# A change to a kernel

A Trainium2 kernel in raw Bass. Each change is traced through the code before it is run; then its result is given, and at the end why.

## The inputs

From the reference program:

~~~python
D_MODEL = 2048
BATCH = 1
SEQ = 256
DEPTH = 2
EPS = 1e-6
NEG = -1e30
QB = 128
MLA_HEADS = 8
MLA_Q_RANK = 384
MLA_KV_RANK = 128
MLA_NOPE = 64
MLA_ROPE = 32
MLA_V = 64
MLA_QK = MLA_NOPE + MLA_ROPE
ROPE_THETA = 10000.0
DIL_HEADS = 12
DIL_HD = 64
DIL_W = DIL_HEADS * DIL_HD
DIL_PATTERNS = ((128, 1), (512, 4), (2048, 16))
N_BUCKETS = 32
BUCKET_MAX_DIST = 1024
ML_HEADS = 4
ML_HD = 192
ML_W = ML_HEADS * ML_HD
ML_CONV = 5
ML_CHUNK = 128
ML_F_BIAS_LO = 3.0
ML_F_BIAS_HI = 6.0
N_GROUPS = 4
EXPERTS_PER_GROUP = 4
N_EXPERTS = N_GROUPS * EXPERTS_PER_GROUP
MOE_TOPK = 2
D_EXPERT = 512
IN_SIZES = (MLA_Q_RANK, MLA_KV_RANK, MLA_ROPE, DIL_W, DIL_W, DIL_W, ML_W, ML_W, ML_W, 4 * ML_HEADS)
C_IN = sum(IN_SIZES)
D_MIX = MLA_HEADS * MLA_V + DIL_W + ML_W
kernel_name = 'hybrid_mla_dilated_mlstm_hmoe_encoder'
~~~

The reference program's inputs, by name, type and shape:

~~~text
x: float32 [1, 256, 2048]
positions: int32 [1, 256]
rel_bias: float32 [32, 12]
norm_mix: float32 [2, 2048]
w_in: float32 [2, 2048, 5168]
mla_norm_cq: float32 [2, 384]
mla_w_uq: float32 [2, 384, 768]
mla_norm_ckv: float32 [2, 128]
mla_w_ukv: float32 [2, 128, 1024]
mla_q_norm: float32 [2, 96]
mla_k_norm: float32 [2, 96]
dil_q_norm: float32 [2, 64]
dil_k_norm: float32 [2, 64]
ml_conv_w: float32 [2, 5, 768]
ml_conv_b: float32 [2, 768]
ml_w_q: float32 [2, 4, 192, 192]
ml_w_k: float32 [2, 4, 192, 192]
ml_gate_bias: float32 [2, 2, 2, 4]
ml_out_norm: float32 [2, 768]
w_out: float32 [2, 2048, 2048]
norm_ffn: float32 [2, 2048]
router_group_w: float32 [2, 2048, 4]
router_group_b: float32 [2, 4]
router_expert_w: float32 [2, 2048, 16]
router_expert_b: float32 [2, 16]
moe_w_gate: float32 [2, 16, 2048, 512]
moe_w_up: float32 [2, 16, 2048, 512]
moe_w_down: float32 [2, 16, 512, 2048]
~~~

## The kernel

This version passes the check below. Parts that the changes do not touch are left out, as marked.

~~~python
from contextlib import ExitStack
import numpy as np
import concourse.bass as bass
from concourse import mybir
F32 = mybir.dt.float32
I32 = mybir.dt.int32
ALU = mybir.AluOpType
ACT = mybir.ActivationFunctionType
AX = mybir.AxisListType.X
P = 128
S = 256
NT = S // P
D = 2048
KT = D // P
DEPTH = 2
EPS = 1e-6
NEG = -1e30
H_A, QR, KVR, NOPE, ROPE, DV_A = 8, 384, 128, 64, 32, 64
QK_A = NOPE + ROPE
HALF = ROPE // 2
ROPE_THETA = 10000.0
H_D, HD_D = 12, 64
# ... lines 23 to 25 left out
H_M, HD_M, TAPS = 4, 192, 5
W_M = H_M * HD_M
CB = HD_M // 2
NCB = W_M // CB
# ... lines 30 to 32 left out
NE_PAD = NE + 2
C_IN = QR + KVR + ROPE + 3 * W_D + 3 * W_M + 4 * H_M
# ... lines 35 to 38 left out
DQ = MG + 4 * H_M
# ... lines 40 to 42 left out
W_V = H_M * (HD_M + 1)
MO = MV + W_V
C_PR = MO + W_M
CH = 256
SLOT = KT * CH
NSLOT = 6
N_MAIN = (C_IN - D_DQ - 4 * H_M) // CH
N_SEQ = N_MAIN - W_M // CH
N_UB = W_M // P
UC = 2 * N_UB * HD_M
# ... lines 53 to 56 left out
R_MIX, R_FFN = 0, KT
# ... lines 58 to 65 left out
R_AQ, R_AK = 0, 1
N_ROW96 = R_AK + 1
MLA_AT = {4 + 2 * s: s for s in range(H_A // 2 + 3)}
# ... lines 69 to 74 stand in the diff
N_PAIR = N_SEQ // 2
HK = KT // 2
K_ID, K_FLIP, K_MASK = 0, P, 2 * P
# ... lines 78 to 111 left out
        self.n, self.at = n, {}
        self.count = {"pre": [0] * n, "layer": [0] * n}
        self.part = "pre"
    def once(self, name, r):
        c = self.count[self.part]
        self.at[name] = (self.part, r, c[r])
        c[r] += 1
    def where(self, name):
        return self.at[name][1]
    def before(self, name, l=0):
# ... lines 122 to 127 left out
def plan_banks():
# ... lines 129 to 138 left out
    for t in range(NT):
        for j in range(4):
            b.once(f"up{t}{j}", [4, 5, 6, 7, 2, 3, 4, 5][4 * t + j])
    b.once("mu2", 0)
    for d in range(2):
        b.once(f"rows{d}", 6 + d)
# ... lines 145 to 150 left out
                    b.once("gcols", 2)
                plan_step(b, at)
    for j in range(2 * N_PAIR, N_SEQ):
# ... lines 154 to 168 stand in the diff
    for j in range(N_OUT):
        b.once(f"ob{j}", j % 2)
    b.once("route", 5)
# ... lines 172 to 175 left out
    b.once("rank", 5)
# ... lines 177 to 199 left out
    if at in MLA_AT:
# ... lines 201 to 203 left out
def plan_attention(b, k, pairs, s):
# ... lines 205 to 209 left out
    if 2 <= s <= pairs + 1:
        for h in (2 * s - 4, 2 * s - 3):
            b.once(f"{k}p{h}", 6 + h % 2)
# ... lines 213 to 230 stand in the diff
IN_XN, IN_PR, IN_BIAS = NSLOT, NSLOT + 1, NSLOT + 2
SUMS_SLOT = 3
AFTER_SUMS = "A1"
def plan_slots():
# ... lines 235 to 238 left out
    for name in FRONT:
# ... lines 240 to 247 left out
        order.append(s)
        r.once(name, s)
        latest[s] = name
# ... lines 251 to 257 stand in the diff
    return r
# ... lines 259 to 265 stand in the diff
LAST_READER.update({f"{n}{j}_{i}": f"{n}_{i}" for n in ("g0", "u0", "g1", "u1") for j in range(2) for i in range(NE // 2)})
LAST_READER.update({f"dn{half}{j}_{i}": f"dy{2 * half + 1}_{i}" for half in range(2) for j in range(2) for i in range(NE // 2)})
class Steps:
# ... lines 269 to 275 left out
def build(nc, a, consts, onehot, lncount, out):
    with ExitStack() as ctx:
# ... lines 278 to 288 left out
        prob = sb("prob", [P, 2, 2, NT, S])
        probf = prob[:, :, :, :, :].rearrange("p a b t n -> p (a b t n)")
        neg_m = sb("neg_m", [H_M, 2, S])
# ... lines 292 to 296 left out
        par96 = sb("par96", [CB, DEPTH, N_ROW96])
        brow = sb("brow", [P, DEPTH, 4 * H_M + NG + NE])
# ... lines 299 to 306 left out
        gcol = sb("gcol", [P, 2, 2, NT, H_M])
# ... lines 308 to 313 left out
        ps = ctx.enter_context(nc.psum_tensor("ps", [P, 8, 512], F32))
# ... lines 315 to 327 left out
        at = KT * S
# ... lines 329 to 331 left out
        rank, picked, comb, seen = (routed[:, n * NT * NE_PAD:(n + 1) * NT * NE_PAD].rearrange("p (t e) -> p t e", t=NT) for n in range(4))
        iota = prf[:, at + 640:at + 640 + CAP]
        combB = prf[:, at + 1024:at + 1024 + NE * S].rearrange("p (e s) -> p e s", e=NE)
        Y = probf[0:2 * CAP, 0:D]
# ... lines 336 to 361 left out
        sg = scr[:, 2048:3072].rearrange("p (b n) -> p b n", b=2)
        xnf = XN[:, :, :].rearrange("p k s -> p (k s)")
# ... lines 364 to 370 stand in the diff
        fbias = probf[0:H_D, 6 * S:8 * S]
        spare = {IN_XN: xnf, IN_PR: prf[:, at + 1024:at + 1024 + SLOT],
# ... lines 373 to 381 left out
        def parts_of(h):
            lo, hi = h * HD_M, (h + 1) * HD_M
            return [(c, max(lo - c * P, 0), min(hi - c * P, P)) for c in range(lo // P, (hi - 1) // P + 1)]
        def grow(d, j):
# ... lines 386 to 388 left out
            return probf[0:H_M, at:at + S]
# ... lines 390 to 403 left out
        def after(name, l, j=0, i=None, stride=0):
            s, n = stages[name]
            return s, l * n + (j + 1) + (0 if i is None else i * stride)
        for name, n in (("sq", 4), ("sq_sum", 1), ("xg_even", KT // 2), ("xg_odd", KT // 2), ("rstd_x", 1), ("xn_n", 1), ("a_sums", 1), ("w_sums", 3 * N_PAIR), ("lat_std", 1), ("lat_n", 1),
                        ("a_roped", 1), ("a_sq", 1), ("a_ss", 1), ("a_std", 1), ("a_n", 1),
                        ("d_sq", 2), ("d_ss", 2), ("u_conv", 1), ("v_ones", 1), ("rb", 1), ("d_std", 1), ("d_n", 1), ("nmax", H_A), ("d_exp", H_D), ("p_scaled", H_A + H_D),
                        ("gate_b", 1), ("gate_ln", 2), ("rows_ready", 2), ("em_ready", 1), ("uc_ready", 1),
                        ("masked", H_M), ("r_ready", H_M), ("m_std", 1), ("o_gate", 1), ("y_ml", 1), ("w_rg", 1), ("sq2", N_OUT), ("acc2", N_OUT),
                        ("e_in", 2), ("e_exp", 2), ("picked", 1), ("flags", 1), ("gm", NE // 2), ("gw", NE // 2)):
            stage(name, n)
        def bank(name):
            return ps[:, BANKS.where(name), :]
        def ready(name, l=0):
            return psum_full[BANKS.where(name)], BANKS.before(name, l) + 1
        def freed(name, l=0):
            return psum_free[BANKS.where(name)], BANKS.before(name, l)
        def copied(name, l=0):
            return psum_free[BANKS.where(name)], BANKS.before(name, l) + 1
        def made(name):
            return psum_full[BANKS.where(name)], 1
        def read(name):
            return psum_free[BANKS.where(name)], 1
# ... lines 426 to 441 left out
        def loaded(name, l):
            s = SLOTS.where(name)
            return slot_full[s], 16 * (SLOTS.before(name, l) + 1)
# ... lines 445 to 511 left out
        def _(pool):
# ... lines 513 to 523 left out
            for l in range(DEPTH):
# ... lines 525 to 536 left out
                pool.wait_ge(*ready(LAST_READER[last], l))
# ... lines 538 to 540 left out
        def _(pe):
            def mm(o, lhsT, rhs, start=True, stop=True):
                return pe.matmul(o, lhsT, rhs, start=start, stop=stop, skip_group_check=True)
            pe.wait_ge(const_in, 16)
            pe.wait_ge(ones_set, 2)
            def project(name, l, w, t):
                if t == 0:
                    pe.wait_ge(*freed(name, l))
# ... lines 549 to 553 left out
                if t == NT - 1:
                    last.then_inc(*made(name))
            def attention(kind, pairs, s, l):
                if s >= 3:
                    u = s - 3
                    name = f"{kind}o{u}"
                    pe.wait_ge(*freed(name, l))
# ... lines 561 to 567 left out
                    last.then_inc(*made(name))
                if 1 <= s <= pairs:
                    u = s - 1
                    for j in range(2):
                        pe.wait_ge(*freed(f"{kind}s{2 * u + j}", l))
                        pe.wait_ge(*copied(f"{kind}t{u}{j if kind == 'a' else 0}", l))
                    for t in range(NT):
                        for j in range(2):
                            qk = qkT[0:QK_A, u % 2, j, :] if kind == "a" else qkT[j * HD_D:(j + 1) * HD_D, u % 2, 0, :]
                            last = mm(bank(f"{kind}s{2 * u + j}")[:, t * S:(t + 1) * S], qk[:, t * P:(t + 1) * P], qk[:, S:2 * S])
                            if t == NT - 1:
                                last.then_inc(*made(f"{kind}s{2 * u + j}"))
                if 2 <= s <= pairs + 1:
                    u = s - 2
                    for j in range(2):
                        h = 2 * u + j
                        name = f"{kind}p{h}"
                        pe.wait_ge(*freed(name, l))
                        pe.wait_ge(*after("p_scaled", l, h + (0 if kind == "a" else H_A)))
                        for kt in range(NT):
                            for t in range(NT):
                                last = pe.transpose(bank(name)[:, (kt * NT + t) * P:(kt * NT + t + 1) * P],
                                                    prob[:, u % 2, j, t, kt * P:(kt + 1) * P], ident)
                        last.then_inc(*made(name))
                if s < pairs and kind == "d":
                    pe.wait_ge(*freed(f"dt{s}0", l))
# ... lines 594 to 597 left out
                    last.then_inc(*made(f"dt{s}0"))
                if s < pairs and kind == "a":
                    for j in range(2):
                        name, h = f"at{s}{j}", 2 * s + j
                        pe.wait_ge(*freed(name, l))
# ... lines 603 to 606 left out
                        last.then_inc(*made(name))
            def project_u(m, l):
                name = f"mu{m}"
                w = slot(name).rearrange("p (k c) -> p k c", k=KT)
                pe.wait_ge(*loaded(name, l))
                pe.wait_ge(*freed(name, l))
                for b in range(2):
# ... lines 614 to 646 stand in the diff
                    name = f"n{g}{d}"
                    pe.wait_ge(*freed(name, l))
                    of = ((0, ((0, 0),)), (1, ((1, 0), (2, 1)))) if d == 0 else ((0, ((0, 0), (1, 1))), (1, ((2, 1),)))
                    for t, parts in of:
                        for j, (blk, s) in enumerate(parts):
                            c = MV + g * (HD_M + 1)
                            last = mm(bank(name)[:, t * S:t * S + HD_M + 1], decay[:, g % 2, d, blk * P:(blk + 1) * P],
                                      PR[:, s, c:c + HD_M + 1], j == 0, j == len(parts) - 1)
                    last.then_inc(*made(name))
            def mixed(l):
                pe.wait_ge(*after("y_ml", l))
                for j in range(5, KT // 2):
                    name = f"y{j}"
                    pe.wait_ge(*freed(name, l))
# ... lines 661 to 665 left out
                    last.then_inc(*made(name))
            def project_out(part, j, q, l):
                name, ks = f"o{part}{j}", (range(K_A) if part == "a" else range(K_A, KT))
                if q == 0:
                    pe.wait_ge(*freed(name, l))
                for n, k in enumerate(ks):
                    at = j * len(ks) + n
                    if q == 0 and (n == 0 or at % TILES == 0):
                        pe.wait_ge(*loaded(f"{part.upper()}{at // TILES}", l))
                    w = slot(f"{part.upper()}{at // TILES}")[:, at % TILES * CH:(at % TILES + 1) * CH]
                    last = mm(bank(name)[:, q * S:(q + 1) * S], w[:, q * P:(q + 1) * P], y_t(k), n == 0, n == len(ks) - 1)
                if q == 1:
                    last.then_inc(*made(name))
            for l in range(DEPTH):
                for j, (_, n) in enumerate(LAT):
                    pe.wait_ge(*loaded(f"c{j}", l))
                    for t in range(NT):
                        project(f"c{j}", l, slot(f"c{j}")[:, 0:KT * n].rearrange("p (k c) -> p k c", k=KT), t)
                        if j == 1 and t == 0:
                            pe.wait_ge(*freed("ssq", l))
                            pe.wait_ge(*after("sq_sum", l))
                            mm(bank("ssq")[:, 0:S], ones[:, 0:P], sq_sum)
                            for u in range(NT):
                                last = mm(bank("ssq")[:, S + u:S + u + 1], sq_sum[:, u * P:(u + 1) * P], ones[:, 0:1])
                            last.then_inc(*made("ssq"))
                if l == 0:
                    pe.wait_ge(bias_in, 48)
                    mm(bank("bias")[0:H_D, :], rb, oh).then_inc(*made("bias"))
                project_u(0, l)
                pe.wait_ge(*after("lat_n", l))
                for t in range(NT):
                    pe.wait_ge(*freed(f"lat{t}", l))
                    for k in range(4):
                        last = pe.transpose(bank(f"lat{t}")[:, k * P:(k + 1) * P], PR[:, t, k * P:(k + 1) * P], ident)
                    last.then_inc(*made(f"lat{t}"))
                project_u(1, l)
                pe.wait_ge(*loaded("up", l))
                pe.wait_ge(*copied("lat1", l))
                for t in range(NT):
                    for j in range(4):
                        name = f"up{t}{j}"
                        pe.wait_ge(*freed(name, l))
# ... lines 708 to 714 left out
                        last.then_inc(*made(name))
# ... lines 716 to 718 left out
                for d in range(2):
                    pe.wait_ge(*freed(f"rows{d}", l))
# ... lines 721 to 724 left out
                    last.then_inc(*made(f"rows{d}"))
                def main(j, t):
                    if t == 0:
                        pe.wait_ge(*loaded(f"m{j}", l))
                    project(f"m{j}", l, slot(f"m{j}").rearrange("p (k c) -> p k c", k=KT), t)
                def product(name, u):
# ... lines 731 to 736 left out
                    if name == "p1":
                        for j in range(2):
                            pe.wait_ge(*loaded(f"m{2 * u + j}", l))
# ... lines 740 to 744 left out
                    pe.wait_ge(*freed(name, l))
                    for k in range(HK):
                        last = mm(bank(name)[:, half * CH:(half + 1) * CH], lhs[:, k, :], rhs[:, k, :], first and k == 0, k == HK - 1)
                    last.then_inc(*made(name))
                def step(at):
                    if at == 3:
                        pe.wait_ge(*freed("gcols", l))
                        for d in range(2):
                            pe.wait_ge(*after("rows_ready", l, d))
                            for n in range(2):
                                for u in range(NT):
                                    c = ((n * 2 + d) * NT + u) * H_M
                                    last = mm(bank("gcols")[:, c:c + H_M], grow(d, (2, 4)[n])[:, u * P:(u + 1) * P], K[0:H_M, 0:H_M])
                        last.then_inc(*made("gcols"))
# ... lines 759 to 772 left out
                            step(4 * u + STEP_AFTER[name])
                for j in range(2 * N_PAIR, N_SEQ):
                    for t in range(NT):
# ... lines 776 to 781 stand in the diff
                    for q in range(2):
                        project_out("a", j, q, l)
                        if 2 * j + q in MLSTM_AT:
                            h = MLSTM_AT[2 * j + q]
                            if h == 1:
                                pe.wait_ge(*after("v_ones", l))
                                for u in range((N_SEQ - 6) // 2, (N_SEQ - 3) // 2):
                                    for name in ("c11", "p5", "c21", "c12"):
# ... lines 790 to 799 stand in the diff
                    pe.wait_ge(*copied(f"y{q}", l))
                def by_token(j):
                    t, g = j // (KT // 4), j % (KT // 4)
                    pe.wait_ge(*freed(f"xt{j}", l))
                    for q in range(4):
                        last = pe.transpose(bank(f"xt{j}")[:, q * P:(q + 1) * P], X[:, 4 * g + q, t * P:(t + 1) * P], ident)
                    last.then_inc(*made(f"xt{j}"))
                def route(j):
                    pe.wait_ge(*copied(f"ob{j}", l))
                    if j == 0:
                        pe.wait_ge(*after("w_rg", l))
                        pe.wait_ge(*freed("route", l))
                    n = P // GROUPS
                    for k in (2 * j, 2 * j + 1):
                        g = k % GROUPS
                        last = mm(bank("route")[g * n:(g + 1) * n, 0:S], w_rt[:, k, :], X[:, k, :], k < GROUPS, k >= KT - GROUPS)
                    if j == N_OUT - 1:
                        last.then_inc(*made("route"))
# ... lines 818 to 826 left out
                pe.wait_ge(*freed("ss2", l))
                pe.wait_ge(*after("acc2", l, N_OUT - 1))
                for t in range(NT):
                    for h in range(2):
                        last = mm(bank("ss2")[:, t:t + 1], sq_acc[:, h * S + t * P:h * S + (t + 1) * P], ones[:, 0:1], h == 0, h == 1)
                last.then_inc(*made("ss2"))
                pe.wait_ge(*freed("lg", l))
                pe.wait_ge(*copied("route", l))
                for t in range(NT):
                    last = mm(bank("lg")[:, t * P:t * P + NG + NE], part_lg[:, t * P:(t + 1) * P], K[:, K_SEL:K_SEL + NG + NE])
                last.then_inc(*made("lg"))
                for j in range(3, NT * KT // 4):
                    by_token(j)
                pe.wait_ge(*freed("rank", l))
# ... lines 841 to 846 left out
                mm(o[:, 2 * NE:3 * NE], ones[:, :], picked[:, 1, 0:NE], False, True).then_inc(*made("rank"))
                def gather(i):
                    pe.wait_ge(*after("gm", l, i))
                    for n in range(4):
                        name = f"gx{n}_{i}"
                        pe.wait_ge(*freed(name, l))
# ... lines 853 to 856 left out
                        last.then_inc(*made(name))
                def expert(n, i):
                    name = f"{n}_{i}"
                    w = [slot(f"{n}{j}_{i}").rearrange("p (k c) -> p k c", k=KT) for j in range(2)]
                    for j in range(2):
                        pe.wait_ge(*loaded(f"{n}{j}_{i}", l))
                    pe.wait_ge(*freed(name, l))
# ... lines 864 to 867 left out
                    last.then_inc(*made(name))
                def turn_h(half, i):
                    name = f"ht{half}_{i}"
                    pe.wait_ge(*copied(f"u{half}_{i}", l))
                    pe.wait_ge(*freed(name, l))
                    for q in range(2):
                        last = pe.transpose(bank(name)[:, q * 2 * CAP:(q + 1) * 2 * CAP], gated[:, (2 * half + q) * P:(2 * half + q + 1) * P], ident)
                    last.then_inc(*made(name))
                def scatter(i, ks):
                    for k in ks:
                        name = f"sc{k}_{i}"
                        pe.wait_ge(*freed(name, l))
                        for q in range(2):
                            last = mm(bank(name)[:, q * S:(q + 1) * S], Y[:, (2 * k + q) * P:(2 * k + q + 1) * P], Sw)
                        last.then_inc(*made(name))
# ... lines 883 to 889 left out
                for i in range(NE // 2):
# ... lines 891 to 905 left out
                    pe.wait_ge(*freed(f"sw_{i}", l))
# ... lines 907 to 909 left out
                    last.then_inc(*made(f"sw_{i}"))
                    for half in range(2):
                        pe.wait_ge(*copied(f"ht{half}_{i}", l))
                    for half in range(2):
                        w = [slot(f"dn{half}{j}_{i}").rearrange("p (k c) -> p k c", k=4) for j in range(2)]
                        for j in range(2):
                            pe.wait_ge(*loaded(f"dn{half}{j}_{i}", l))
                        for q in range(2):
                            name = f"dy{2 * half + q}_{i}"
                            pe.wait_ge(*freed(name, l))
# ... lines 920 to 923 left out
                            last.then_inc(*made(name))
# ... lines 925 to 970 left out
        def value_cuts(j):
            c, hi, cuts = j * CH, (j + 1) * CH, []
# ... lines 973 to 997 left out
        def _(dve):
# ... lines 999 to 1046 left out
            def convolve(j, l):
                s = j - TAPS // 2
                lo, hi = max(0, -s), S - max(0, s)
                if s == 0:
                    dve.wait_ge(*loaded("mw", l))
# ... lines 1052 to 1103 left out
            for l in range(DEPTH):
# ... lines 1105 to 1206 left out
                def weight_sum(n, u):
                    wa, wb = w_of(2 * u), w_of(2 * u + 1)
                    if n == 0:
                        for j in (2 * u, 2 * u + 1):
                            dve.wait_ge(*loaded(f"m{j}", l))
# ... lines 1212 to 1244 left out
                def evict(name, u):
# ... lines 1246 to 1253 left out
                    for lo, n, ca, cb in cells(u):
                        to, plus = {"p6": ((0, cb), (1, ca)), "w": ((1, cb), (1, ca)), "p5": ((1, cb), (1, cb)),
                                    "c21": ((1, ca), (1, ca)), "c12": ((0, cb), (0, cb))}[name]
                        ins = dve.tensor_tensor(PR[:, to[0], to[1]:to[1] + n], o[:, lo:lo + n], PR[:, plus[0], plus[1]:plus[1] + n], ALU.add)
                    ins.then_inc(*read(f"{name}_{u}"))
                def step(at):
# ... lines 1260 to 1268 left out
                    if at == 11:
# ... lines 1270 to 1272 left out
                        for n, lo in enumerate((DQ, DK)):
                            w = t_h(PR[:, :, lo:lo + W_D], H_D)
# ... lines 1275 to 1279 left out
                    if at == 15:
                        dve.tensor_copy(PR[:, :, MV + HD_M:MV + W_V:HD_M + 1], ones[:, 0:NT * H_M].rearrange("p (t h) -> p t h", t=NT)).then_inc(*signal("v_ones"))
# ... lines 1282 to 1293 left out
                            weight_sum(("p6", "w").index(name) + 2, u)
                        if name in STEP_AFTER:
                            step(4 * u + STEP_AFTER[name])
# ... lines 1297 to 1305 stand in the diff
                    for d in range(2):
                        for at, t, b in DIAGONAL[d]:
                            ins = dve.scalar_tensor_tensor(decay[:, h % 2, d, at:at + P], bank(f"w{h}")[:, d * S + t * P:d * S + (t + 1) * P],
                                                           gcol[:, 0, d, b, h:h + 1], masks[d], ALU.add, ALU.add)
                    ins.then_inc(*signal("masked"))
                def weighted(h):
                    dve.wait_ge(*ready(f"ms{h}", l))
                    dve.wait_ge(*copied(f"w{h}", l))
                    for d, lo, hi, src in ((0, 0, S, 0), (0, S, S + P, S + P), (1, 0, P, 0), (1, P, P + S, S)):
                        w = decay[:, h % 2, d, lo:hi]
                        ins = dve.tensor_tensor(w, w, bank(f"ms{h}")[:, src:src + hi - lo], ALU.mult)
                    ins.then_inc(*read(f"ms{h}"))
                def divisors(g):
                    dens = [bank(f"n{g}{d}").rearrange("p (t n) -> p t n", t=NT)[:, :, HD_M] for d in range(2)]
# ... lines 1320 to 1329 left out
                def both_ways(g):
                    dve.wait_ge(*after("r_ready", l, g))
                    dve.wait_ge(*copied(f"n{g}0", l))
                    for t in range(NT):
                        h_row = PR[:, t, MU + g * HD_M:MU + (g + 1) * HD_M]
                        ins = dve.scalar_tensor_tensor(h_row, bank(f"n{g}1")[:, t * S:t * S + HD_M], dn[:, 1, 1, t:t + 1], h_row, ALU.mult, ALU.add)
# ... lines 1336 to 1340 left out
                def mix(l):
                    dve.wait_ge(*after("m_std", l))
                    do(dve.reciprocal(rstd_m[:, :, :], std_m[:, :, :]))
                    for t in range(NT):
                        for h in range(H_M):
                            y, o = (PR[:, t, c + h * HD_M:c + (h + 1) * HD_M] for c in (MU, MO))
                            ins = dve.scalar_tensor_tensor(y, y, rstd_m[:, h, t:t + 1], o, ALU.mult, ALU.mult)
                            if t == NT - 1 and h == H_M - 1:
                                ins.then_inc(*signal("y_ml"))
                    for j in (5, 7):
                        dve.wait_ge(*ready(f"y{j}", l))
                        for q in range(2):
                            kk = 2 * j + q
                            ins = dve.tensor_scalar(XN[:, kk, :], bank(f"y{j}")[:, q * S:(q + 1) * S], pcol(l, R_MLO + kk - 10), None, ALU.mult)
# ... lines 1355 to 1361 stand in the diff
                        if q == 1:
# ... lines 1363 to 1373 stand in the diff
                        if 2 * j + q == MIX_AT:
                            mix(l)
# ... lines 1376 to 1404 left out
                def key_row(lo, n):
                    return K[:, lo:lo + n].unsqueeze(1).to_broadcast([P, NT, n])
                def first_of(o, x, top, keys, n):
                    do(dve.tensor_tensor(o, x, over(top, n), ALU.is_equal))
                    do(dve.tensor_tensor(o, o, keys, ALU.mult))
# ... lines 1410 to 1438 left out
                dve.wait_ge(*ready("rank", l))
                own.did(dve.tensor_reduce(rs1[:, 4, 0:1], bank("rank")[:, 2 * NE:3 * NE], AX, ALU.max))
                dve.tensor_tensor(rank[:, :, 0:NE], bank("rank")[:, 0:2 * NE].rearrange("p (t e) -> p t e", t=NT), picked[:, :, 0:NE],
                                  ALU.subtract).then_inc(*read("rank"))
# ... lines 1443 to 1445 left out
                dve.wait_ge(*copied("rank", l))
# ... lines 1447 to 1488 left out
                with dve.If(due > 0):
                    dve.scalar_tensor_tensor(comb2, rank[:, :, 0:NE], CAP - 0.5, comb[:, :, 0:NE], ALU.is_gt, ALU.mult).then_inc(sweep_dve, 1)
# ... lines 1491 to 1524 left out
        def _(act):
# ... lines 1526 to 1531 left out
            def gained(k, l):
                act.activation(XN[:, k, :], X[:, k, :], ACT.Copy, scale=pcol(l, R_MIX + k)).then_inc(*signal("xg_odd"))
# ... lines 1534 to 1543 left out
            for l in range(DEPTH):
                def attention(kind, pairs, cols, s):
                    if s >= 3:
# ... lines 1547 to 1549 left out
                        if kind == "a":
                            act.activation(y_t(u), src, ACT.Copy).then_inc(*read(f"ao{u}"))
                        else:
                            act.activation(y_t(4 + u), src.rearrange("p (t n) -> p t n", t=NT), ACT.Copy).then_inc(*read(f"do{u}"))
                    if 1 <= s <= pairs:
                        u = s - 1
                        for j in range(2):
# ... lines 1557 to 1561 left out
                            for t in range(NT):
                                src = bank(f"as{h}")[:, t * S:(t + 1) * S] if kind == "a" else prob[:, u % 2, j, t, :]
                                ins = act.activation(prob[:, u % 2, j, t, :], src, ACT.Exp, bias=nmx[:, u % 2, j, t:t + 1],
                                                     scale=1.0 if kind == "a" else -1.0, accum_out=psum_p[:, u % 2, j, t:t + 1])
# ... lines 1566 to 1584 left out
                act.activation(std_b, bank("ssq")[:, 0:S + NT], ACT.Sqrt, bias=eps[:, 0:1], scale=1.0 / D).then_inc(*read("ssq"))
# ... lines 1586 to 1600 left out
                act.activation(std_lat[:, 1, :], ss_lat[:, 1, :], ACT.Sqrt, bias=eps[:, 0:1], scale=1.0 / KVR).then_inc(*signal("lat_std"))
                for t in range(NT):
                    for j in range(2):
                        name = f"up{t}{j}"
                        act.wait_ge(*ready(name, l))
                        act.activation(q_mla[:, t, j * 384:(j + 1) * 384], bank(name)[:, 0:384], ACT.Copy).then_inc(*read(name))
# ... lines 1607 to 1610 left out
                act.activation(std_a[:, :, :, :].rearrange("p n t h -> p (n t h)"), ss_a[:, :, :, :].rearrange("p n t h -> p (n t h)"), ACT.Sqrt, bias=eps[:, 0:1], scale=1.0 / QK_A).then_inc(*signal("a_std"))
                act.wait_ge(bias_out, 16)
                for d in range(2):
                    act.wait_ge(*ready(f"rows{d}", l))
# ... lines 1615 to 1621 left out
                def evict(name, u):
                    act.wait_ge(*ready(f"{name}_{u}", l))
                    for lo, n, ca, _ in cells(u):
                        t = int(name == "p1")
                        ins = act.activation(PR[:, t, ca:ca + n], bank(f"{name}_{u}")[:, lo:lo + n], ACT.Copy)
                    ins.then_inc(*read(f"{name}_{u}"))
                def step(at):
# ... lines 1629 to 1641 left out
                    if at == 11:
                        act.wait_ge(*after("d_ss", l, 1))
                        act.activation(std_d[:, :, :, :].rearrange("p n t h -> p (n t h)"), ss_d[:, :, :, :].rearrange("p n t h -> p (n t h)"), ACT.Sqrt, bias=eps[:, 0:1], scale=1.0 / HD_D).then_inc(*signal("d_std"))
                    if at == 12:
                        act.wait_ge(*after("u_conv", l))
                        act.activation(uc[:, :, :], uc[:, :, :], ACT.Silu).then_inc(*signal("uc_ready"))
# ... lines 1648 to 1656 left out
                for j in range(2 * N_PAIR, N_SEQ):
                    for t in range(NT):
                        if t == NT - 1:
                            act.wait_ge(*ready(f"m{j}", l))
                            c = MO + (j - (N_SEQ - 3)) * CH
                            act.activation(PR[:, :, c:c + CH], bank(f"m{j}").rearrange("p (t c) -> p t c", t=NT), ACT.Copy).then_inc(*read(f"m{j}"))
                        step(NT * j + t)
                for name in ("c11", "p5", "c21", "c12"):
                    act.wait_ge(*copied(f"{name}_{N_PAIR - 1}", l))
# ... lines 1666 to 1674 stand in the diff
                        act.activation(decay[:, h % 2, d, at:at + P], bank(f"w{h}")[:, d * S + t * P:d * S + (t + 1) * P], ACT.Exp,
                                       bias=gcol[:, 0, d, b, h:h + 1])
                        ends = decay[:, h % 2, d, :].rearrange("p (b n) -> p b n", n=P)[:, ::2, :]
                        ins = act.activation(ends, ends, ACT.Exp)
                    ins.then_inc(*read(f"w{h}"))
                def one_way(g):
                    act.wait_ge(*after("r_ready", l, g))
                    for t in range(NT):
                        ins = act.activation(PR[:, t, MU + g * HD_M:MU + (g + 1) * HD_M], bank(f"n{g}0")[:, t * S:t * S + HD_M],
                                             ACT.Copy, scale=dn[:, 1, 0, t:t + 1])
                    ins.then_inc(*read(f"n{g}0"))
                def squares_m(g):
                    act.wait_ge(*copied(f"n{g}1", l))
                    if g:
                        own.wait()
# ... lines 1690 to 1703 stand in the diff
                        if 2 * j + q == MIX_AT:
                            own.wait()
                            act.activation(std_m[:, :, :].rearrange("p h t -> p (h t)"), ss_m[:, :, :].rearrange("p h t -> p (h t)"), ACT.Sqrt, bias=eps[:, 0:1], scale=1.0 / HD_M).then_inc(*signal("m_std"))
                            act.wait_ge(*ready("y6", l))
                            for n in range(2):
                                kk = 12 + n
                                ins = act.activation(XN[:, kk, :], bank("y6")[:, n * S:(n + 1) * S], ACT.Copy, scale=pcol(l, R_MLO + kk - 10))
                            ins.then_inc(*read("y6"))
                def by_token(j):
                    act.wait_ge(*ready(f"xt{j}", l))
                    act.activation(xtok[:, j // (KT // 4), j % (KT // 4) * 512:(j % (KT // 4) + 1) * 512], bank(f"xt{j}"), ACT.Copy).then_inc(*read(f"xt{j}"))
# ... lines 1715 to 1721 left out
                act.activation(ss2[:, :], bank("ss2")[:, 0:NT], ACT.Sqrt, bias=eps[:, 0:1], scale=1.0 / D).then_inc(*read("ss2"))
# ... lines 1723 to 1731 left out
                def gathered(i, ns):
                    for n in ns:
                        name = f"gx{n}_{i}"
                        act.wait_ge(*ready(name, l))
                        for k in range(4):
                            ins = act.activation(XG[:, 4 * n + k, :], bank(name)[:, k * 2 * CAP:(k + 1) * 2 * CAP], ACT.Copy,
                                                 scale=pcol(l, R_FFN + 4 * n + k))
                        ins.then_inc(*read(name))
                gathered(0, (0, 2))
                for i in range(NE // 2):
# ... lines 1742 to 1747 left out
                    for n in (0, 2):
                        act.wait_ge(*ready(f"dy{n}_{i}", l))
                        act.activation(Y[:, n * 512:(n + 1) * 512], bank(f"dy{n}_{i}")[0:2 * CAP, :], ACT.Copy).then_inc(*read(f"dy{n}_{i}"))
# ... lines 1751 to 1765 left out
    lead, (rows, c) = w.shape[:-2], w.shape[-2:]
# ... lines 1767 to 1770 left out
def laid_out(inputs):
# ... lines 1772 to 1774 left out
    up = np.concatenate([tiled(w["mla_w_uq"], H_A * QK_A)[:, 0], w["mla_w_ukv"]], axis=2)
    mqk = np.concatenate([tiled(w[n].reshape(DEPTH, W_M, HD_M), HD_M)[:, 0] for n in ("ml_w_q", "ml_w_k")], axis=2)
    def by_chunk(rows):
        tiles = rows.reshape(DEPTH, -1, P, N_OUT, CH).transpose(0, 3, 1, 2, 4).reshape(DEPTH, -1, TILES, P, CH)
# ... lines 1779 to 1806 left out
~~~

## The check

Each version is built for the chip and then run in the instruction-level simulator with its race detector on. The run must end, and the outputs must be finite and agree with the reference within bounds. A version can fail by a data race, a semaphore race, a deadlock, NaN or inf, wrong values, a read of memory that it has not written, or a refusal by the build. The simulator fills memory that was never written with NaN and refuses most reads of bytes that still belong to an earlier tile.

## Change 1, to the kernel above

~~~diff
--- before.py
+++ after.py
@@ -69,6 +69,7 @@
 DIL_AT = {2 + s: s for s in range(H_D // 2 + 3)}
 CONV_AT = {3: 2, 5: 0, 7: 1, 9: 3, 11: 4}
 MLSTM_AT = {1 + 2 * h: h for h in range(H_M + 1)}
+H_TOP = HD_M - P
 MIX_AT = 14
 PRODUCTS = ("p1", "p6", "c11", "w", "p5", "c21", "c12")
 STEP_AFTER = {"p6": 0, "w": 1, "p5": 2, "c12": 3}
@@ -154,15 +155,22 @@
         b.once(f"m{j}", N_PAIR % 2)
         for t in range(NT):
             plan_step(b, NT * j + t)
-    plan_mlstm(b, 0, "qw")
+    plan_queries_keys(b, 0)
     for j in range(N_OUT):
         b.once(f"oa{j}", j % 2)
         for q in range(2):
             if 2 * j + q in MLSTM_AT:
                 h = MLSTM_AT[2 * j + q]
-                plan_mlstm(b, h - 1, "n")
-                plan_mlstm(b, h, "s")
-                plan_mlstm(b, h + 1, "qw")
+                if h >= 1:
+                    b.once(f"n{h - 1}0", 6)
+                    b.once(f"n{h - 1}1", 7)
+                if h in (0, 2):
+                    for j2 in range(2):
+                        b.once(f"ms{h + j2}", ((5, 4), (2, 3))[h // 2][j2])
+                if h == 1:
+                    plan_queries_keys(b, 1)
+                if h == 2:
+                    b.once("w3", 5)
             if 2 * j + q == MIX_AT:
                 for y in range(5, KT // 2):
                     b.once(f"y{y}", y - 3)
@@ -213,18 +221,14 @@
     if s < pairs:
         for n in range(2 if k == "a" else 1):
             b.once(f"{k}t{s}{n}", 2 + n)
-def plan_mlstm(b, h, parts):
-    if not 0 <= h < H_M:
-        return
-    if "n" in parts:
-        b.once(f"n{h}0", 6)
-        b.once(f"n{h}1", 7)
-    if "s" in parts:
-        b.once(f"ms{h}", 5)
-    if "q" in parts:
-        b.once(f"mq{h}", 2)
-        b.once(f"mk{h}", 3)
-        b.once(f"w{h}", 4)
+def plan_queries_keys(b, g):
+    for n, c in enumerate("abc"):
+        b.once(f"mq{c}{g}", 2 + n)
+    if g == 0:
+        b.once("w0", 6)
+        b.once("w1", 7)
+    else:
+        b.once("w2", 5)
 FRONT = [f"c{j}" for j in range(3)] + ["up"] + [f"mu{j}" for j in range(3)] + ["mw"] + [f"m{j}" for j in range(N_SEQ)]
 FRONT += [f"A{j}" for j in range(N_OUT * K_A // TILES)] + [f"B{j}" for j in range(N_OUT * (KT - K_A) // TILES)]
 EXPERT = [f"{n}{j}_{i}" for i in range(NE // 2) for n in ("g0", "u0", "g1", "u1", "dn0", "dn1") for j in range(2)]
@@ -251,7 +255,7 @@
         if name == "mw":
             held.add(s)
     rank = {n: i for i, n in enumerate(FRONT)}
-    rank["mw"] = rank["A4"] + 0.5
+    rank["mw"] = rank["A1"] + 0.5
     experts = [IN_BIAS] + sorted(range(NSLOT), key=lambda n: rank[latest[n]]) + [IN_XN, IN_PR]
     for j, name in enumerate(EXPERT):
         r.once(name, experts[j % len(experts)])
@@ -259,7 +263,7 @@
 BANKS, SLOTS = plan_banks(), plan_slots()
 DIAGONAL = (((0, 0, 0), (S, 1, 1)), ((0, 0, 0), (S, 1, 1)))
 ACROSS = ((P, 1, 0), (P, 0, 1))
-LAST_READER = {"up": "up13", "mw": f"mk{H_M - 1}"}
+LAST_READER = {"up": "up13", "mw": f"mqc{H_M // 2 - 1}"}
 LAST_READER.update({f"A{i}": f"oa{(TILES * (i + 1) - 1) // K_A}" for i in range(N_OUT * K_A // TILES)})
 LAST_READER.update({f"B{i}": f"ob{(TILES * (i + 1) - 1) // (KT - K_A)}" for i in range(N_OUT * (KT - K_A) // TILES)})
 LAST_READER.update({f"m{j}": f"{('c21', 'c12')[j % 2]}_{j // 2}" for j in range(2 * N_PAIR)})
@@ -364,7 +368,7 @@
         mw = ring[:, SLOTS.where("mw"), :]
         w_qk = mw[:, 0:UC].rearrange("p (n b e) -> p n b e", n=2, b=N_UB)
         uc = mw[:, UC:UC + N_UB * S].rearrange("p (b s) -> p b s", b=N_UB)
-        mqk = prob[0:CB, :, :, :, :].rearrange("p b q t n -> p b q (t n)")
+        mqk = probf[:, 0:6 * S].rearrange("p (n c s) -> p n c s", n=2, c=3)
         oh = probf[0:N_BUCKETS, 0:2 * S]
         rb = probf[0:N_BUCKETS, 2 * S:2 * S + H_D]
         lnc = probf[0:H_D, 4 * S:6 * S]
@@ -614,33 +618,46 @@
                     for k in range(KT):
                         last = mm(bank(name)[:, b * S:(b + 1) * S], w[:, k, b * P:(b + 1) * P], XN[:, k, :], k == 0, k == KT - 1)
                 last.then_inc(*made(name))
-            def queries_keys(h, l):
-                for n, c in enumerate("qk"):
-                    name = f"m{c}{h}"
-                    pe.wait_ge(*freed(name, l))
-                    if h == 0 and n == 0:
-                        pe.wait_ge(*after("uc_ready", l))
-                        pe.wait_ge(*loaded("mw", l))
-                    for e in range(2):
-                        for i, (b, lo, hi) in enumerate(parts_of(h)):
-                            last = mm(bank(name)[0:CB, e * S:(e + 1) * S], w_qk[lo:hi, n, b, e * CB:(e + 1) * CB], uc[lo:hi, b, :],
-                                      i == 0, i == 1)
-                    last.then_inc(*made(name))
+            def queries_keys(g, l):
+                a, b, c = 3 * g, 3 * g + 1, 3 * g + 2
+                top, low = slice(0, H_TOP), slice(H_TOP, P)
+                out = [[bank(f"mq{'abc'[(3 * n + i) // 2]}{g}")[:, (3 * n + i) % 2 * S:((3 * n + i) % 2 + 1) * S] for i in range(3)] for n in range(2)]
+                for i in "abc":
+                    pe.wait_ge(*freed(f"mq{i}{g}", l))
+                if g == 0:
+                    pe.wait_ge(*after("uc_ready", l))
+                    pe.wait_ge(*loaded("mw", l))
+                for n in range(2):
+                    o = out[n]
+                    mm(o[0], w_qk[:, n, a, 0:P], uc[:, a, :], True, False)
+                    mm(o[2], w_qk[:, n, c, H_TOP:HD_M], uc[:, c, :], True, False)
+                    mm(o[0], w_qk[top, n, b, 0:P], uc[top, b, :], False, True)
+                    mm(o[2], w_qk[low, n, b, H_TOP:HD_M], uc[low, b, :], False, True)
+                    mm(o[1][top, :], w_qk[:, n, a, P:HD_M], uc[:, a, :], True, False)
+                    mm(o[1][low, :], w_qk[:, n, c, 0:H_TOP], uc[:, c, :], True, False)
+                    mm(o[1][top, :], w_qk[top, n, b, P:HD_M], uc[top, b, :], False, True).then_inc(*made(f"mq{'ab'[n]}{g}"))
+                    last = mm(o[1][low, :], w_qk[low, n, b, 0:H_TOP], uc[low, b, :], False, True)
+                last.then_inc(*made(f"mqc{g}"))
+            def row_of_maxima(h, l):
                 name = f"w{h}"
                 pe.wait_ge(*freed(name, l))
                 for d in range(2):
                     last = mm(bank(name)[:, d * S:(d + 1) * S], K[0:H_M, h:h + 1].to_broadcast([H_M, P]), grow(d, 0))
                 last.then_inc(*made(name))
-            def scores(h, l):
-                name = f"ms{h}"
-                pe.wait_ge(*freed(name, l))
-                pe.wait_ge(*copied(f"mq{h}", l))
-                pe.wait_ge(*copied(f"mk{h}", l))
+            def scores(g, l):
+                for c in "abc":
+                    pe.wait_ge(*copied(f"mq{c}{g}", l))
+                for j in range(2):
+                    pe.wait_ge(*freed(f"ms{2 * g + j}", l))
                 for s in range(NT):
-                    for e in range(2):
-                        last = mm(bank(name)[:, s * S:(s + 1) * S], mqk[:, h % 2, 1, e * S + s * P:e * S + (s + 1) * P],
-                                  mqk[:, h % 2, 0, e * S:(e + 1) * S], e == 0, e == 1)
-                last.then_inc(*made(name))
+                    o = [bank(f"ms{2 * g + j}")[:, s * S:(s + 1) * S] for j in range(2)]
+                    for j in range(2):
+                        mm(o[j], mqk[:, 1, 2 * j, s * P:(s + 1) * P], mqk[:, 0, 2 * j, :], True, False)
+                    for j in range(2):
+                        rows = slice(j * H_TOP, (j + 1) * H_TOP)
+                        last = mm(o[j], mqk[rows, 1, 1, s * P:(s + 1) * P], mqk[rows, 0, 1, :], False, True)
+                        if s == NT - 1:
+                            last.then_inc(*made(f"ms{2 * g + j}"))
             def values(g, l):
                 pe.wait_ge(*copied(f"ms{g}", l))
                 for d in range(2):
@@ -776,6 +793,8 @@
                         main(j, t)
                         step(NT * j + t)
                 queries_keys(0, l)
+                for h in range(2):
+                    row_of_maxima(h, l)
                 pe.wait_ge(*copied(f"ao{H_A // 2 - 1}", l))
                 pe.wait_ge(*copied(f"do{H_D // 2 - 1}", l))
                 for j in range(N_OUT):
@@ -790,10 +809,12 @@
                                         pe.wait_ge(*copied(f"{name}_{u}", l))
                             if h >= 1:
                                 values(h - 1, l)
-                            if h < H_M:
-                                scores(h, l)
-                            if h + 1 < H_M:
-                                queries_keys(h + 1, l)
+                            if h in (0, 2):
+                                scores(h // 2, l)
+                            if h == 1:
+                                queries_keys(1, l)
+                            if h in (1, 2):
+                                row_of_maxima(h + 1, l)
                         if 2 * j + q == MIX_AT:
                             mixed(l)
                 for q in range(5, KT // 2):
@@ -1297,9 +1318,13 @@
                 for j in range(2 * N_PAIR, N_SEQ):
                     for t in range(NT):
                         step(NT * j + t)
+                def keys(g):
+                    dve.wait_ge(*ready(f"mqc{g}", l))
+                    if g:
+                        for j in range(2):
+                            dve.wait_ge(*ready(f"ms{2 * g - 2 + j}", l))
+                    dve.tensor_scalar(mqk[:, 1, 1:3, :].rearrange("p c s -> p (c s)"), bank(f"mqc{g}"), HD_M ** -0.5, None, ALU.mult).then_inc(*read(f"mqc{g}"))
                 def masked(h):
-                    dve.wait_ge(*ready(f"mk{h}", l))
-                    dve.tensor_scalar(mqk[:, h % 2, 1, :], bank(f"mk{h}")[0:CB, :], HD_M ** -0.5, None, ALU.mult).then_inc(*read(f"mk{h}"))
                     if h == 0:
                         dve.wait_ge(*copied("gcols", l))
                     dve.wait_ge(*ready(f"w{h}", l))
@@ -1355,7 +1380,9 @@
                         ins.then_inc(*read(f"y{j}"))
                 dve.wait_ge(rw_in, (l + 1) * 16)
                 dve.tensor_tensor(w_rt, w_rt, par[:, l, R_FFN:R_FFN + KT].unsqueeze(2).to_broadcast([P, KT, P // GROUPS]), ALU.mult).then_inc(*signal("w_rg"))
+                keys(0)
                 masked(0)
+                masked(1)
                 dve.wait_ge(x_back, 16 * (l + 1))
                 for j in range(N_OUT):
                     for q in range(2):
@@ -1363,11 +1390,17 @@
                             add_out(f"oa{j}", j)
                         if 2 * j + q in MLSTM_AT:
                             h = MLSTM_AT[2 * j + q]
+                            if h == 3:
+                                weighted(3)
                             if h >= 1:
                                 divisors(h - 1)
-                            if h < H_M:
+                            if h in (0, 2):
                                 weighted(h)
-                            if h + 1 < H_M:
+                            if h == 0:
+                                weighted(1)
+                            if h == 1:
+                                keys(1)
+                            if h in (1, 2):
                                 masked(h + 1)
                             if h >= 1:
                                 both_ways(h - 1)
@@ -1666,9 +1699,17 @@
                 for j in range(2 * N_PAIR, N_SEQ):
                     act.wait_ge(*copied(f"m{j}", l))
                 act.activation(PR[:, :, MO:MO + W_M], PR[:, :, MO:MO + W_M], ACT.Sigmoid).then_inc(*signal("o_gate"))
+                def queries(g):
+                    if g:
+                        for j in range(2):
+                            act.wait_ge(*ready(f"ms{2 * g - 2 + j}", l))
+                    act.wait_ge(*ready(f"mqa{g}", l))
+                    act.activation(mqk[:, 0, 0:2, :].rearrange("p c s -> p (c s)"), bank(f"mqa{g}"), ACT.Copy).then_inc(*read(f"mqa{g}"))
+                    act.wait_ge(*ready(f"mqb{g}", l))
+                    act.wait_ge(*ready(f"mqc{g}", l))
+                    act.activation(mqk[:, 0, 2, :], bank(f"mqb{g}")[:, 0:S], ACT.Copy)
+                    act.activation(mqk[:, 1, 0, :], bank(f"mqb{g}")[:, S:2 * S], ACT.Copy, scale=HD_M ** -0.5).then_inc(*read(f"mqb{g}"))
                 def decays(h):
-                    act.wait_ge(*ready(f"mq{h}", l))
-                    act.activation(mqk[:, h % 2, 0, :], bank(f"mq{h}")[0:CB, :], ACT.Copy).then_inc(*read(f"mq{h}"))
                     act.wait_ge(*after("masked", l, h))
                     for d in range(2):
                         at, t, b = ACROSS[d]
@@ -1690,14 +1731,18 @@
                     for t in range(NT):
                         own.did(act.activation(scr[:, 2048 + t * HD_M:2048 + (t + 1) * HD_M], PR[:, t, MU + g * HD_M:MU + (g + 1) * HD_M], ACT.Square,
                                                accum_out=ss_m[:, g, t:t + 1]))
+                queries(0)
                 decays(0)
+                decays(1)
                 for j in range(N_OUT):
                     for q in range(2):
                         if 2 * j + q in MLSTM_AT:
                             h = MLSTM_AT[2 * j + q]
                             if h >= 1:
                                 one_way(h - 1)
-                            if h + 1 < H_M:
+                            if h == 1:
+                                queries(1)
+                            if h in (1, 2):
                                 decays(h + 1)
                             if h >= 1:
                                 squares_m(h - 1)
~~~

### Trace

1. Hunks in order.
- `H_TOP = HD_M - P` is 64.
- `plan_banks`: mqa0/mqb0/mqc0 on banks 2/3/4, w0/w1 on 6/7. At h=0, ms0/ms1 on 5/4. At h=1, n0 on 6/7, mq?1 on 2/3/4, w2 on 5. At h=2, n1 on 6/7, ms2/ms3 on 2/3, w3 on 5.
- `plan_mlstm` is replaced by `plan_queries_keys`.
- Slot rank of `mw` moves to A1+0.5; `LAST_READER["mw"]` becomes mqc1.
- `mqk` becomes `probf[:, 0:6*S]` viewed [128, 2, 3, 256].
- PE: `queries_keys(g)`, `row_of_maxima(h)` and `scores(g)`, with new call places.
- DVE: `keys(g)`, and the order of `masked` and `weighted`.
- ACT: `queries(g)`, and the order of `decays`.

2. Plan order against PE issue order. MLSTM_AT is {1:0, 3:1, 5:2, 7:3, 9:4}. PE issues mq?0, w0, w1; then ms0, ms1; then n00, n01, mq?1, w2; then n10, n11, ms2, ms3, w3; then n2 and n3. The plan books the same order in every bank: bank 4 is mqc0, ms1, mqc1, y7; bank 5 is ms0, w2, w3; bank 6 is w0, n00, n10, n20, n30. The counts agree.

3. Channel mapping for g=0 has a, b, c = 0, 1, 2. Head 0 owns channels 0..191, which is chunk 0 and the top 64 rows of chunk 1. Head 1 owns the low 64 rows of chunk 1 and chunk 2. o[0] is head 0 outputs 0..127, o[2] is head 1 outputs 64..191, o[1][top] is head 0 outputs 128..191, and o[1][low] is head 1 outputs 0..63. `scores` contracts piece 2j over 128 rows and piece 1 over rows 64j..64j+63. The sum for each head is complete, 128+64 = 192. g=1 shifts chunks to 3, 4, 5 the same way.

4. Where the pieces sit: index 3n+i, bank (3n+i)//2, half (3n+i)%2. For n=0, o[0] is mqa half 0, o[1] is mqa half 1 and o[2] is mqb half 0. For n=1, o[0] is mqb half 1, o[1] is mqc half 0 and o[2] is mqc half 1. ACT's `mqa -> mqk[:,0,0:2]`, `mqb[:, 0:S] -> mqk[:,0,2]`, `mqb[:, S:2*S] -> mqk[:,1,0]`, and DVE's `mqc -> mqk[:,1,1:3]`, match this.

5. Do the start flags clear an open group? In mqa, o[0] closes with `False, True` before `o[1][top]` starts. The top piece covers quadrants 0-1 and the low one 2-3, so the second start leaves the first's bits alone, by the Trainium skill's PSUM page (zero region is bank × quadrants written). In mqb, o[2] of n=0 is closed before o[0] of n=1 starts. In mqc, o[2] closes before o[1]. In `scores` the two open groups sit in two banks, and s=0 closes before s=1. Accumulation holds.

6. Row tiles meeting in one bank × quadrant: the top-row matmul for o[0] and the low-row one for o[2] go to mqa and mqb (n=0), or mqb and mqc (n=1). The o[1] pair differs in quadrants. In `scores`, j=0 and j=1 differ in banks. No two adjacent half-height matmuls share a bank × quadrant.

7. Which instruction signals each bank? For n=0 the tail is:
`mm(o[1][top, :], w_qk[top, n, b, P:HD_M], uc[top, b, :], False, True).then_inc(*made(f"mq{'ab'[n]}{g}"))`
`last = mm(o[1][low, :], w_qk[low, n, b, 0:H_TOP], uc[low, b, :], False, True)`
With n=0 the increment is made("mqa0"), on the seventh matmul. The eighth matmul still writes o[1][low], which step 4 places in mqa half 1, bank 2 columns 256..511, partitions 64..127. Its completion is behind no mqa increment; the next PE increment is mqb's, seven matmuls further on in n=1.

8. The reader: `act.wait_ge(*ready(f"mqa{g}", l))`, then at once `act.activation(mqk[:, 0, 0:2, :]..., bank(f"mqa{g}"), ACT.Copy)`. `ready` is psum_full[2] at before+1, met exactly by the seventh matmul. The copy reads all 128 partitions and all 512 columns of bank 2. Could another ACT wait already cover the eighth? For g=0 the printed waits just ahead are copies of c11, p5, c21, c12 and m{j}, all tied to earlier PE work; the mqb and mqc waits come after this copy. For g=1 the added waits are ready(ms0) and ready(ms1), also issued before `queries_keys(1)`. None covers it.

9. Does in-order PE help? Matmuls start and complete in program order, so the eighth completes after the seventh, which is the wrong direction: ACT may start upon the seventh. The write to bank 2, quadrants 2-3, is unordered with ACT's read of the same bytes. That is a missing edge on every schedule and in both groups and layers. The PSUM page also makes the overlap a bank collision.

10. The same question for mqb: its increment is on the n=1 top piece, which lies in mqc, while q2 and k0 were both finished earlier in program order. Closed. mqc is signalled by `last`, the very end, and `keys` waits for it. Closed.

11. mqk reuse at g=1: `queries(1)` and `keys(1)` wait for ready ms0 and ms1, whose signals sit on the final s=1 matmuls. ms0's last is followed by ms1's, and both are awaited. `scores` waits for copied a, b and c, so all 6S columns are written, aside from the race. Whether prob rows above 95 carry other live data rests on left-out lines; the `fbias` view begins at 6*S, outside the new range.

12. decay buffers: masked(2) overwrites buffer 0 after divisors(0) at h=1, and masked(3) overwrites buffer 1 after divisors(1) at h=2; the wait inside divisors is left out. weighted(1) at h=0 and weighted(3) at h=3 come before the values that need them. PE's values(0) needs copied ms0, given at h=0. No cycle is visible: mqc1 needs ms1 read, w2 needs ms0 read, and DVE gives both at h=0 before `keys(1)`.

13. Slot `mw`: `mqc1` is the last reader's final matmul, after all w_qk and uc reads. Consistent with the earlier rank.

14. Weighing: the mapping, groups, plan order and reuse hold. The mqa signal is one matmul early, and the reader takes the region that matmul writes. It is unordered on every schedule, so the race detector should meet it first; stale values would only be a consequence. Forecast: a data race on bank 2 between PE and ACT.

Verdict before the run: it fails with a data race (chance of passing: 4 in 100).

### Result

The version failed with a data race.

~~~text
PsumBankConflict: PSUM bank conflict (core 0): PE WRITE(ps) and the earlier PE WRITE(ps) both use PSUM bank 3, partitions 0-31, and nothing orders them: the earlier instruction is PE instruction #880 and engine PE is only synchronized with PE instructions through #860. PSUM collision: two Tensor Engine matmuls from different row tiles (stationary operands at SBUF partitions 64 and 0, tiling mode 64x128) write the same PSUM bank quadrant (partitions 0-127 and 0-127) without ordering. The PE array runs different row tiles of one tiling mode concurrently; on trn2 this is NRT error 1004 (PSUM_COLLISION) at 4 or more fp32 columns per matmul and silently wrong sums at 1-2 columns.
Prior Instruction I-1884 :  PE Matmult out=[dt.float32@ps_set+1536:[[4096, 128], [1, 256]]] in=[dt.float32@ring_set+1575424:[[24576, 64], [1, 256]], dt.float32@ring_set+1573120:[[24576, 64], [1, 128]]] start_tensor_calc=False stop_tensor_calc=True tile_size=(64, 128) tile_position=(64, 0) 
Current Instruction I-1891 :  PE Matmult out=[dt.float32@ps_set+1792:[[4096, 128], [1, 256]]] in=[dt.float32@ring_set+2560:[[24576, 64], [1, 256]], dt.float32@ring_set+1344:[[24576, 64], [1, 128]]] start_tensor_calc=False stop_tensor_calc=True tile_size=(64, 128) tile_position=(0, 0) 
~~~

## Trying a fix

The message names two PE writes in bank 3, partitions 0-127. The prior, at 1536, is q2's low-row matmul (`o[2]`, `n=0`, stationary partition 64). The current, at 1792, is k0's top-row matmul (`o[0]`, `n=1`, partition 0), seven matmuls later. Both use mode 64x128; no PE wait separates them. The change's `out` mapping pairs q2 with k0 in mqb; step 6 of the trace checked only adjacent matmuls. A repair must order the `n=0` matmuls before k0's top-row one. Steps 7 to 9 found another fault, mqa signalled one matmul early. Moving that signal to the eighth `n=0` matmul, then making PE wait for it, cures both and keeps the copies. Group 1 runs the same lines; in `scores` the half-height matmuls of each bank have one row tile.

~~~diff
--- before.py
+++ after.py
@@ -632,10 +632,16 @@
                     mm(o[0], w_qk[:, n, a, 0:P], uc[:, a, :], True, False)
                     mm(o[2], w_qk[:, n, c, H_TOP:HD_M], uc[:, c, :], True, False)
+                    if n == 1:
+                        pe.wait_ge(*ready(f"mqa{g}", l))
                     mm(o[0], w_qk[top, n, b, 0:P], uc[top, b, :], False, True)
                     mm(o[2], w_qk[low, n, b, H_TOP:HD_M], uc[low, b, :], False, True)
                     mm(o[1][top, :], w_qk[:, n, a, P:HD_M], uc[:, a, :], True, False)
                     mm(o[1][low, :], w_qk[:, n, c, 0:H_TOP], uc[:, c, :], True, False)
-                    mm(o[1][top, :], w_qk[top, n, b, P:HD_M], uc[top, b, :], False, True).then_inc(*made(f"mq{'ab'[n]}{g}"))
+                    last = mm(o[1][top, :], w_qk[top, n, b, P:HD_M], uc[top, b, :], False, True)
+                    if n == 1:
+                        last.then_inc(*made(f"mqb{g}"))
                     last = mm(o[1][low, :], w_qk[low, n, b, 0:H_TOP], uc[low, b, :], False, True)
+                    if n == 0:
+                        last.then_inc(*made(f"mqa{g}"))
                 last.then_inc(*made(f"mqc{g}"))
             def row_of_maxima(h, l):
~~~

PE's wait now covers all `n=0` matmuls, including q2's low-row one, before k0's top-row matmul starts. ACT's mqa wait also covers the eighth. Each bank still gets one increment, and the awaited one is issued before the wait, so no count changes and no cycle arises. Pairs in different tiling modes within mqa were passed before the message. The remaining risk is a hidden fault in the wider `mqk` rows, the `mw` slot plan or left-out lines. Chance of passing: 77 in 100.

The patched version passed the check.

The run confirms that the wait and the moved signal together satisfy the check; neither was run alone, and the patched version was not run on a chip. The patch cures the fault. Its wait orders more than the reported pair needs: k0's top-row matmul now waits for the eighth `n=0` matmul, though the fourth is the one it met. "A repair must order the `n=0` matmuls" is false: separate banks for q2 and k0 would also do, through the `out` mapping.

## Why change 1 failed

The deciding rule, in the message and the Trainium skill's PSUM page: different row tiles of one tiling mode may not write one bank and quadrant unordered.

The old kernel computed one head per bank, so its half-height part had one row tile (rows 0-63 for heads 0 and 2, 64-127 for heads 1 and 3).

The page measured real collisions for such tiles. Whether this pair overlaps on a chip, with full-height matmuls between, is unsettled and not run.

The trace in hindsight. Right outcome, wrong cause. Step 6 decided it: it compared `o[0]` and `o[2]` only within one n and closed on "No two adjacent half-height matmuls share a bank × quadrant", which is true only of back-to-back instructions and too weak. At n=1 the half-height matmuls 12 and 15 both write mqc in quadrants 0-1 from different row tiles, though with different tile sizes, 64x128 and 64x64. At n=0 matmuls 3 and 8 do the same in mqa, in quadrants 2-3. The patched version keeps both pairs and passed. The reported pair is matmuls 4 and 11, across n.

Step 14 is false: "the race detector should meet it first" and "a data race on bank 2 between PE and ACT"; the message gives bank 3, PE against PE.

The early mqa increment of steps 7-9 recounts as real in the code: matmul 7 signals, matmul 8 still writes bank 2. No run reported it, and the patched version signals on matmul 8. Steps 11 and 12 rested partly on left-out lines.

To carry over. When half-height matmuls are packed into shared PSUM banks, list every write to each bank across all loop trips with its row tile, tiling mode and quadrants. Then ask what orders each two writes that share a quadrant and come from different row tiles of one mode. Comparing only neighbours within one trip misses the other pairs.
